# A change to a kernel

A Trainium2 kernel in Tile for eight cores. Each change is traced through the code before it is run; then its result is given, and at the end why.

## The inputs

From the reference program:

~~~python
D_MODEL = 1024
BATCH = 1
SEQ = 1024
DEPTH = 1
D_PLE = 256
D_FF = 2816
NH_M = 4
DV_M = D_MODEL // 8
DK_M = DV_M // 2
CHUNK_M = 64
CONV_W = 4
NH_F = 8
DH_F = D_MODEL // 16
Q_BLOCK = 128
D_MIX = NH_M * DV_M + NH_F * DH_F
IN_SIZES = (2 * NH_M * DK_M, NH_M * DV_M, NH_M * DV_M, 2 * NH_M,
            NH_F * DH_F, NH_F * DH_F, NH_F * DH_F, NH_F)
N_IN = sum(IN_SIZES)
EPS = 1e-6
MLSTM_F_BIAS = 3.0
FOX_F_BIAS = 2.0
kernel_name = "hymba_mlstm_fox_macaron"
_drawn_inputs = setup_float32
def setup_float32(seed: int = 0) -> dict:
    key = jax.random.key(0)
    ks = jax.random.split(key, 24)
    f32 = jnp.float32
    def nrm(k, shape, fan_in):
        return jax.random.normal(k, shape, f32) * fan_in ** -0.5
    def gain(k, n):
        return 1.0 + 0.02 * jax.random.normal(k, (DEPTH, n), f32)
    b_gates = jnp.concatenate(
        [0.1 * jax.random.normal(ks[9], (DEPTH, NH_M), f32),
         MLSTM_F_BIAS + 0.1 * jax.random.normal(ks[10], (DEPTH, NH_M), f32)], axis=-1)
    return {
        "x": jax.random.normal(ks[0], (BATCH, SEQ, D_MODEL), f32),
        "p": jax.random.normal(ks[1], (DEPTH, BATCH, SEQ, D_PLE), f32),
        "ffn1_norm": gain(ks[2], D_MODEL),
        "ffn1_w_gate": nrm(ks[3], (DEPTH, D_MODEL, D_FF), D_MODEL),
        "ffn1_w_up": nrm(ks[4], (DEPTH, D_MODEL, D_FF), D_MODEL),
        "ffn1_w_down": nrm(ks[5], (DEPTH, D_FF, D_MODEL), D_FF),
        "mix_norm": gain(ks[6], D_MODEL),
        "w_in": nrm(ks[7], (DEPTH, D_MODEL, N_IN), D_MODEL),
        "conv_qk": nrm(ks[8], (DEPTH, CONV_W, 2 * NH_M * DK_M), CONV_W),
        "b_mlstm_gates": b_gates,
        "b_fox_f": FOX_F_BIAS + 0.1 * jax.random.normal(ks[11], (DEPTH, NH_F), f32),
        "mlstm_out_norm": gain(ks[12], NH_M * DV_M),
        "fox_out_norm": gain(ks[13], NH_F * DH_F),
        "w_out": nrm(ks[14], (DEPTH, D_MIX, D_MODEL), D_MIX),
        "ffn2_norm": gain(ks[15], D_MODEL),
        "ffn2_w_gate": nrm(ks[16], (DEPTH, D_MODEL, D_FF), D_MODEL),
        "ffn2_w_up": nrm(ks[17], (DEPTH, D_MODEL, D_FF), D_MODEL),
        "ffn2_w_down": nrm(ks[18], (DEPTH, D_FF, D_MODEL), D_FF),
        "ple_gate_norm": gain(ks[19], D_MODEL),
        "w_ple_gate": nrm(ks[20], (DEPTH, D_MODEL, D_MODEL), D_MODEL),
        "w_ple_proj": nrm(ks[21], (DEPTH, D_PLE, D_MODEL), D_PLE),
        "ple_proj_norm": gain(ks[22], D_MODEL),
        "final_norm": 1.0 + 0.02 * jax.random.normal(ks[23], (D_MODEL,), f32),
    }
def setup_float32(seed=0):
    import zlib
    import numpy as np
    out = dict(_drawn_inputs(seed))
    spreads = {}
    factors = {'ffn1_norm': 5.541,
     'mix_norm': 2.888,
     'mlstm_out_norm': 58.832,
     'fox_out_norm': 35.842,
     'ffn2_norm': 8.0,
     'ple_gate_norm': 64.0,
     'ple_proj_norm': 60.92,
     'final_norm': 8.47}
    for name, (base, spread) in spreads.items():
        noise = np.random.default_rng([zlib.crc32(name.encode()), seed]).standard_normal(out[name].shape)
        drawn = base * np.exp(spread * noise) if base else spread * noise
        out[name] = __import__('jax').numpy.asarray(drawn.astype(out[name].dtype))
    for name, factor in factors.items():
        out[name] = (out[name] * factor).astype(out[name].dtype)
    return out
def setup_inputs():
    return {k: jnp.asarray(v).astype(jnp.bfloat16) for k, v in setup_float32(0).items()}
~~~

## The kernel

This version passes the check below.

~~~python
from contextlib import ExitStack
import concourse.bass as bass
from concourse import mybir
from concourse.libnrt import PhysicalAddress, get_dma_mask_from_physical
ACT = mybir.ActivationFunctionType
ALU = mybir.AluOpType
BF = mybir.dt.bfloat16
HF = mybir.dt.float16
F32 = mybir.dt.float32
AX = mybir.AxisListType
CHIP = [list(range(8))]
D = 1024
KT = D // 128
FF = 1408
FT = FF // 128
CHUNKS = ((0, 2), (2, 3), (5, 4), (9, 2))
EPS = 1e-6
NEG = -1.0e30
def input_shard_spec():
    eight = ("core_a", "core_b", "hbm")
    spec = {"fox_out_norm": (None, eight)}
    for f in ("ffn1", "ffn2"):
        spec[f + "_w_gate"] = (None, None, "hbm")
        spec[f + "_w_up"] = (None, None, "hbm")
        spec[f + "_w_down"] = (None, "hbm", None)
    return spec
def kernel(tc, ins, outs):
    nc = tc.nc
    with ExitStack() as ctx:
        ctx.enter_context(nc.allow_non_contiguous_dma(reason="small strided loads"))
        ctx.enter_context(nc.allow_low_precision("16-bit operands of fp32 accumulations"))
        Kernel(tc, nc, ins, outs[0], ctx).run()
class Kernel:
    def __init__(self, tc, nc, ins, out, ctx):
        self.tc, self.nc, self.ins, self.out = tc, nc, ins, out
        pool = lambda name, bufs: ctx.enter_context(tc.sbuf_pool(name=name, bufs=bufs))
        self.cst = pool("cst", 1)
        self.wts = pool("wts", 1)
        self.act = pool("act", 1)
        self.wk = pool("wk", 2)
        self.ps = ctx.enter_context(tc.psum_pool(name="ps", bufs=1))
    def bank(self, name, shape=(128, 512), dt=F32, tag="misc"):
        return self.ps.tile(list(shape), dt, name=name, tag=tag, bufs=2)
    def rstd(self, ssq, n, name, scale=1.0):
        nc = self.nc
        shape = list(ssq.shape)
        r = self.wk.tile(shape, F32, name=name, tag="rstd" + str(shape[1]))
        q = 1.0 / (scale * scale)
        nc.vector.tensor_scalar(out=r[:], in0=ssq, scalar1=q / n, scalar2=q * EPS, op0=ALU.mult, op1=ALU.add)
        nc.gpsimd.tensor_tensor(out=r[:], in0=r[:], in1=self.mhalf[:].broadcast_to(shape), op=ALU.pow)
        return r
    def row_rstd(self, h, name, hold=None):
        nc = self.nc
        if name == "nm1_r":
            sq = self.act.tile([128, D], BF, name=name + "_sq", tag="x1")
        else:
            sq = self.wk.tile([128, D], BF, name=name + "_sq", tag="sq", bufs=1)
        own = "N" if name == "nm1_r" else ""
        ssq = self.wk.tile([128, 2], F32, name=name + "_ssq", tag="ssq" + own)
        for n in range(2):
            sl = slice(n * 512, (n + 1) * 512)
            nc.scalar.activation(sq[:, sl], h[:, sl], ACT.Square, accum_out=ssq[:, n : n + 1])
        r = self.wk.tile([128, 1], F32, name=name, tag="rstd1" + own)
        i = nc.vector.scalar_tensor_tensor(out=r[:], in0=ssq[:, 0:1], scalar=D * EPS, in1=ssq[:, 1:2], op0=ALU.add, op1=ALU.add)
        if hold:
            self.after(i, hold)
        nc.gpsimd.tensor_tensor(out=r[:], in0=r[:], in1=self.mhalf[:], op=ALU.pow)
        return r
    def norm_T(self, h, gT, name, lat=2.0, hold=None, tag="misc"):
        nc = self.nc
        r = self.row_rstd(h, name + "_r", hold)
        dr = self.wk.tile([128, 128], HF, name=name + "_d", tag="diagN" if name == "nm1" else "diag")
        nc.vector.tensor_scalar(out=dr[:], in0=self.ident[:], scalar1=r[:], scalar2=D**0.5, op0=ALU.mult, op1=ALU.mult)
        yield 0.0, lat
        uT = self.act.tile([128, KT, 128], HF, name=name + "_T", tag="uTN" if name == "nm1" else "uT", bufs=1 if name == "nm1" else 2)
        g = gT[:].unsqueeze(2).broadcast_to([128, KT, 128])
        for n in range(2):
            pt = self.bank(name + "p", (128, 4, 128), tag=tag)
            for k in range(4):
                kk = n * 4 + k
                nc.tensor.matmul(pt[:, k, :], h[:, kk * 128 : (kk + 1) * 128], dr[:], start=True, stop=True)
            m = 4 - 2 * n
            self.mark[name] = nc.vector.tensor_tensor(out=uT[:, n * 4 : n * 4 + m, :], in0=pt[:, 0:m, :], in1=g[:, n * 4 : n * 4 + m, :], op=ALU.mult)
            for k in range(m, 4):
                nc.scalar.mul(uT[:, n * 4 + k, :], pt[:, k, :], gT[:, n * 4 + k : n * 4 + k + 1])
        yield 0.6, 0.8
        return uT
    def after(self, later, earlier):
        later, earlier = (getattr(i, "ins", i) for i in (later, earlier))
        info = mybir.DependencyInfo(mybir.DependencyClass.NoSync, mybir.DependencyReason.SCHED_ONLY)
        self.tc.add_manual_dep(later, earlier.name, info, reason="issue order")
    def pair_send(self, dst, src):
        tc = self.tc
        with tc.collective(replica_groups=CHIP, shared_outs=[dst], sems=1, alternate_barrier_sems=True) as cc:
            for arm in tc.SwitchCoreId([mybir.EngineType.Pool], n=128):
                me = int(arm)
                pa = PhysicalAddress.from_phys(me ^ 1)
                mask = get_dma_mask_from_physical(me, me ^ 1)
                cc.remote_dma(dst, src, remote_sem=cc.sems[0], pid=pa.pnc, routing_id=pa.rid, dma_engine_mask=mask)
            cc.wait_inc(cc.sems[0], 16, acquire=[dst], expected_ns=2500)
    def spread(self, dst, src, **pattern):
        tc = self.tc
        with tc.collective(replica_groups=CHIP, shared_outs=[dst], sems=1) as cc:
            inc = cc.remote_dma_broadcast_einops(dst, src, remote_sem=cc.sems[0], **pattern)
            cc.wait_inc(cc.sems[0], inc, acquire=[dst])
    def constants(self):
        nc = self.nc
        c = self.cst
        self.ident = c.tile([128, 128], HF, name="ident")
        nc.gpsimd.memset(self.ident[:], 1.0)
        nc.gpsimd.affine_select(out=self.ident[:], in_=self.ident[:], pattern=[[-1, 128]], compare_op=ALU.is_equal, fill=0.0, base=0, channel_multiplier=1)
        self.identq = c.tile([128, 128], HF, name="identq")
        nc.vector.tensor_scalar_mul(self.identq[:], self.ident[:], 1.0 / 16)
        self.mhalf = c.tile([128, 1], F32, name="mhalf")
        nc.gpsimd.memset(self.mhalf[:], -0.5)
        self.identb = c.tile([128, 128], BF, name="identb")
        nc.vector.tensor_copy(self.identb[:], self.ident[:])
        self.maskq = c.tile([128, 128], BF, name="maskq")
        nc.gpsimd.memset(self.maskq[:], 0.0)
        nc.gpsimd.affine_select(out=self.maskq[:], in_=self.maskq[:], pattern=[[-1, 128]], compare_op=ALU.is_ge, fill=NEG, base=0, channel_multiplier=1)
        self.maskT = c.tile([128, 4, 128], BF, name="maskT")
        nc.gpsimd.memset(self.maskT[:], 0.0)
        nc.gpsimd.affine_select(out=self.maskT[:], in_=self.maskT[:], pattern=[[0, 4], [1, 128]], compare_op=ALU.is_ge, fill=NEG, base=0, channel_multiplier=-1)
        self.neg8 = c.tile([128, 128], HF, name="neg8")
        nc.gpsimd.memset(self.neg8[:], -8.0)
    def core_constants(self):
        nc, ins, c = self.nc, self.ins, self.cst
        pid_f = c.tile([68, 1], F32, name="pidf")
        pid_h = c.tile([68, 1], F32, name="pidh")
        iota = c.tile([68, 16], F32, name="iota")
        nc.gpsimd.iota(iota[:], [[1, 16]], base=0, channel_multiplier=0, allow_small_or_imprecise_dtypes=True)
        tab = nc.dram_tensor("pid_tab", [68, 16], F32, kind="Internal")
        nc.sync.dma_start(out=tab[:, :], in_=iota[:])
        nc.sync.dma_start(out=pid_f[:], in_=tab[:, bass.ds(self.pid, 1)])
        nc.sync.dma_start(out=pid_h[:], in_=tab[:, bass.ds(self.pid // 2, 1)])
        row = c.tile([68, 1], F32, name="rowi")
        nc.gpsimd.iota(row[:], [[1, 1]], base=0, channel_multiplier=1, allow_small_or_imprecise_dtypes=True)
        self.sel = c.tile([68, 2, 4], HF, name="sel")
        for n, cols in enumerate((((pid_h, 0, 1.0), (pid_h, 32, 1.0), (pid_h, 64, 1.0), (pid_f, 4, -1.0)), ((pid_h, 0, 1.0), (pid_h, 0, -1.0), (pid_h, 0, -1.0), (pid_f, 4, -1.0)))):
            for i, (pidt, base, value) in enumerate(cols):
                t = self.sel[:, n, i : i + 1]
                nc.vector.tensor_scalar(out=t, in0=row[:], scalar1=-float(base), scalar2=pidt[:], op0=ALU.add, op1=ALU.is_equal)
                if value != 1.0:
                    nc.vector.tensor_scalar_mul(t, t, value)
        self.selC = c.tile([68, 128], HF, name="selC")
        nc.vector.tensor_scalar_mul(self.selC[:], self.sel[:, 0, 3:4].broadcast_to([68, 128]), 8.0)
        self.selG = c.tile([68, 2, 128], HF, name="selG")
        for n in range(2):
            nc.vector.tensor_scalar_mul(self.selG[:, n, :], self.sel[:, n, 2:3].broadcast_to([68, 128]), -1.0)
        conv = c.tile([128, 2, 4], BF, name="conv")
        nc.gpsimd.memset(conv[0:64, :, :], 0.0)
        src = ins["conv_qk"][0].rearrange("w c -> c w")
        h64 = (self.pid // 2) * 64
        nc.sync.dma_start(out=conv[64:128, 0, :], in_=src[bass.ds(h64, 64), :])
        nc.sync.dma_start(out=conv[64:128, 1, :], in_=src[bass.ds(h64 + 256, 64), :])
        convf = c.tile([128, 2, 4], F32, name="convf")
        nc.vector.tensor_copy(convf[:], conv[:])
        self.taps = c.tile([128, 2, 4, 128], BF, name="taps")
        nc.gpsimd.memset(self.taps[:], 0.0)
        for a in range(2):
            for j in range(4):
                nc.vector.tensor_scalar_mul(self.taps[64:128, a, j, a * 64 : a * 64 + 64], self.ident[64:128, 64:128], convf[64:128, a, j : j + 1])
        b = c.tile([36, 1], BF, name="gb")
        nc.gpsimd.memset(b[:], 0.0)
        bm, bf = ins["b_mlstm_gates"], ins["b_fox_f"]
        nc.sync.dma_start(out=b[0:4, :], in_=bm[:, 4:8].rearrange("o c -> c o"))
        nc.sync.dma_start(out=b[4:12, :], in_=bf[:, :].rearrange("o c -> c o"))
        nc.sync.dma_start(out=b[32:36, :], in_=bm[:, 0:4].rearrange("o c -> c o"))
        self.gbias = c.tile([36, 1], F32, name="gbias")
        nc.vector.tensor_copy(self.gbias[:], b[:])
        self.gm = c.tile([128, 512], BF, name="gm")
        self.gf = c.tile([128, 64], BF, name="gf")
    def gain(self, src, tag):
        g = self.cst.tile([128, D], BF, name="g_" + tag, tag="g_" + tag)
        self.nc.sync.dma_start(out=g[:], in_=src.partition_broadcast(128))
        return g
    def gain_T(self, name):
        b = self.cst.tile([128, KT], BF, name="gTb_" + name)
        self.nc.sync.dma_start(out=b[:], in_=self.ins[name][0].rearrange("(k p) -> p k", p=128))
        g = self.cst.tile([128, KT], F32, name="gT_" + name)
        self.nc.gpsimd.tensor_copy(g[:], b[:])
        return g
    def load(self, tag, src, shape, after=None):
        t = self.wts.tile(list(shape), BF, name=tag, tag=tag)
        n = -(-shape[1] * shape[2] // 2048)
        step = shape[1] // n
        for o in range(0, shape[1], step):
            e = min(o + step, shape[1])
            self.paced(self.nc.sync.dma_start(out=t[:, o:e, :], in_=src[:, o:e, :]), after)
        return t
    def paced(self, inst, after=None):
        inst = getattr(inst, "ins", inst)
        dep = mybir.DependencyInfo(mybir.DependencyClass.Sync, mybir.DependencyReason.DATA)
        if self.pace and len(self.bulk) >= 2:
            self.tc.add_manual_dep(inst, self.bulk[-2].name, dep, reason="paced load")
        if after is not None:
            self.tc.add_manual_dep(inst, getattr(after, "ins", after).name, dep, reason="load after exchange")
        self.bulk.append(inst)
    def ffn_load(self, f, after=(None,) * 4, extra=None):
        ins = self.ins
        wg, wu, wd = ins[f + "_w_gate"][0], ins[f + "_w_up"][0], ins[f + "_w_down"][0]
        w = {}
        for c, (j0, nj) in enumerate(CHUNKS):
            o, n = j0 * 128, nj * 128
            for nm, src in (("g", wg), ("u", wu)):
                w[nm, c] = self.load(f"w{nm}{c}", src[:, o : o + n].rearrange("(k p) c -> p k c", p=128), (128, KT, n), after[c])
            w["d", c] = self.load(f"wd{c}", wd[o : o + n, :].rearrange("(j p) c -> p j c", p=128), (128, nj, D), after[c])
            if c == 0 and extra:
                extra()
        return w
    def win_load(self):
        nc = self.nc
        src = self.ins["w_in"][0]
        rows = lambda ap: ap.rearrange("(k p) c -> p k c", p=128)
        h = self.hbm
        self.wgate = self.wts.tile([128, KT, 36], BF, name="wgate")
        nc.gpsimd.memset(self.wgate[:], 0.0)
        for o, n, at in ((1540, 4, 0), (3080, 8, 4), (1536, 4, 32)):
            nc.sync.dma_start(out=self.wgate[:, :, at : at + n], in_=rows(src[:, o : o + n]))
        self.win = {
            "f": self.load("win_f", rows(src[:, bass.ds(h * 512 + 1544, 512)]), (128, KT, 512)),
            "m": self.load("win_m", rows(src[:, bass.ds(h * 256, 256)]), (128, KT, 256)),
            "v": self.load("win_v", rows(src[:, bass.ds(h * 2056 + 512, 512)]), (128, KT, 512)),
        }
        self.core_constants()
        self.win["o"] = self.load("win_o", rows(src[:, 1024:1536]), (128, KT, 512))
        nc.sync.dma_start(out=self.gm[:], in_=self.ins["mlstm_out_norm"][0].partition_broadcast(128))
        nc.sync.dma_start(out=self.gf[:], in_=self.ins["fox_out_norm"][0].partition_broadcast(128))
    def halves(self, nm, tags, after=None):
        src = self.ins[nm][0]
        return [self.load(tags[n], src[:, n * 512 : (n + 1) * 512].rearrange("(k p) c -> p k c", p=128), (128, KT, 512), after) for n in range(2)]
    def ffn(self, f, w, uT, hold=()):
        nc = self.nc
        pd = [self.ps.tile([128, 512], F32, name=f"{f}pd{n}", tag=f"pd{n}", bufs=1) for n in range(2)]
        def chunk(j):
            c = next(i for i, (o, n) in enumerate(CHUNKS) if o <= j < o + n)
            return c, j - CHUNKS[c][0]
        def down(j, act):
            c, jj = chunk(j)
            for n in range(2):
                nc.tensor.matmul(pd[n][:], act[:], w["d", c][:, jj, n * 512 : (n + 1) * 512], start=(j == 0), stop=(j == FT - 1))
        prev = []
        for j in range(FT):
            c, jj = chunk(j)
            pg = self.bank(f"{f}pg", (128, 2, 128), tag="pg")
            for half, nm in enumerate("gu"):
                for k in range(KT):
                    nc.tensor.matmul(pg[:, half, :], w[nm, c][:, k, jj * 128 : (jj + 1) * 128], uT[:, k, :], start=(k == 0), stop=(k == KT - 1))
            if len(prev) == 2:
                down(*prev.pop(0))
            t = self.wk.tile([128, 128], F32, name=f"{f}t", tag="fft")
            nc.scalar.activation(t[:], pg[:, 0, :], ACT.Tanh, scale=0.5)
            s = self.wk.tile([128, 128], F32, name=f"{f}s", tag="ffs", bufs=1)
            i = nc.vector.scalar_tensor_tensor(out=s[:], in0=t[:], scalar=1.0, in1=pg[:, 0, :], op0=ALU.add, op1=ALU.mult)
            for first, mark in hold:
                if j >= first:
                    self.after(i, self.mark[mark])
            a = self.wk.tile([128, 128], HF, name=f"{f}a", tag="ffa", bufs=3)
            nc.vector.scalar_tensor_tensor(out=a[:], in0=s[:], scalar=1.0 / 32, in1=pg[:, 1, :], op0=ALU.mult, op1=ALU.mult)
            prev.append((j, a))
            yield 1.6, 0.0, 1
        for p in prev:
            down(*p)
        return pd
    def ffn_reduce(self, f, pd, h_in, h):
        nc = self.nc
        send = self.act.tile([128, D], HF, name=f + "send", tag="send")
        recv = self.act.tile([128, D], HF, name=f + "recv", tag="recv")
        nc.vector.tensor_scalar_mul(send[:, 0:512], pd[0][:], 8.0)
        nc.scalar.mul(send[:, 512:1024], pd[1][:], 8.0)
        self.pair_send(recv[:], send[:])
        for n in range(2):
            sl = slice(n * 512, (n + 1) * 512)
            nc.vector.scalar_tensor_tensor(out=h[:, sl], in0=pd[n][:], scalar=8.0, in1=h_in[:, sl], op0=ALU.mult, op1=ALU.add)
        yield 0.4, 3.5
        for n in range(2):
            sl = slice(n * 512, (n + 1) * 512)
            self.mark[f] = nc.vector.tensor_tensor(out=h[:, sl], in0=h[:, sl], in1=recv[:, sl], op=ALU.add)
    def project(self, ph, uT, tag):
        nc, a = self.nc, self.act
        pgt = self.bank("pgt", (36, 128), tag=tag)
        for k in range(KT):
            nc.tensor.matmul(pgt[:], self.wgate[:, k, :], uT[:, k, :], start=(k == 0), stop=(k == KT - 1))
        ab = a.tile([12, 128], F32, name="ab", tag="abka")
        gl = a.tile([36, 128], F32, name="gl")
        nc.vector.tensor_scalar(out=gl[:], in0=pgt[:], scalar1=self.gbias[:], scalar2=None, op0=ALU.add)
        send = a.tile([128, 8, 192], HF, name="zsend", tag="zsend")
        recv = a.tile([128, 8, 192], HF, name="zrecv", tag=f"zrecv{ph}")
        pz = self.bank("pzf", (128, 4, 128), tag=tag)
        for t in range(4):
            for k in range(KT):
                nc.tensor.matmul(pz[:, t, :], self.win["f"][:, k, t * 128 : (t + 1) * 128], uT[:, k, :], start=(k == 0), stop=(k == KT - 1))
        dst = send[0:64, :, 0:128].rearrange("p (t two) c -> p t two c", two=2)
        nc.vector.tensor_copy(dst[:, :, 0, :], pz[0:64, :, :])
        nc.scalar.copy(dst[:, :, 1, :], pz[64:128, :, :])
        nc.scalar.activation(ab[:], gl[0:12, :], ACT.Abs)
        nc.scalar.activation(ab[:], ab[:], ACT.Exp, scale=-1.0)
        nc.scalar.activation(ab[:], ab[:], ACT.Ln, bias=1.0)
        pz = self.bank("pzm", (128, 2, 128), tag=tag)
        for t in range(2):
            for k in range(KT):
                nc.tensor.matmul(pz[:, t, :], self.win["m"][:, k, t * 128 : (t + 1) * 128], uT[:, k, :], start=(k == 0), stop=(k == KT - 1))
        dst = send[64:128, :, 0:128].rearrange("p (t hh two) c -> p t hh two c", t=2, two=2)
        for hh in range(2):
            i = pz[hh * 64 : hh * 64 + 64, :, :].unsqueeze(2).broadcast_to([64, 2, 2, 128])
            nc.vector.tensor_copy(dst[:, :, hh, :, :], i)
        nc.vector.scalar_tensor_tensor(out=gl[0:12, :], in0=gl[0:12, :], scalar=0.0, in1=ab[:], op0=ALU.min, op1=ALU.subtract)
        gr = self.rows
        nc.vector.tensor_tensor_scan(gr[0:12, :], gl[0:12, :], self.zer[0:12, 0:1].broadcast_to([12, 128]), 0.0, ALU.add, ALU.add)
        nc.vector.tensor_tensor(out=gr[32:36, :], in0=gl[32:36, :], in1=gr[0:4, :], op=ALU.subtract)
        nc.vector.tensor_tensor_scan(gr[64:68, :], gr[32:36, :], gr[32:36, :], -3.0e38, ALU.max, ALU.max)
        gp = a.tile([68, 2, 128], HF, name="gp")
        nc.vector.tensor_copy(gp[:, 0, :], gr[:])
        nc.vector.tensor_tensor(out=gp[:, 1, :], in0=gr[:], in1=gp[:, 0, :], op=ALU.subtract)
        gall = a.tile([68, 8, 2, 128], HF, name="gall", tag="gall")
        yield 4.0, 0.0
        pn = self.bank("pzv", tag=tag)
        for k in range(KT):
            nc.tensor.matmul(pn[:], uT[:, k, :], self.win["v"][:, k, :], start=(k == 0), stop=(k == KT - 1))
        src = pn[:].rearrange("p (s c) -> p s c", s=8)
        sent = nc.scalar.copy(send[:, :, 128:192], src)
        with self.tc.collective(replica_groups=CHIP, shared_outs=[gall[:], recv[:]], sems=1) as cc:
            inc = cc.remote_dma_broadcast_einops(gall[:].rearrange("p s a c -> p s (a c)"), gp[:].rearrange("p a c -> p (a c)"), remote_sem=cc.sems[0], repeat="R p c -> S p R c")
            inc += cc.remote_dma_broadcast_einops(recv[:], send[:], remote_sem=cc.sems[0], rearrange="R p S c -> S p R c")
            cc.wait_inc(cc.sems[0], inc, acquire=[gall[:], recv[:]])
        yield 1.8, 0.0
        po = self.bank("pzo", tag=tag)
        for k in range(KT):
            nc.tensor.matmul(po[:], uT[:, k, :], self.win["o"][:, k, :], start=(k == 0), stop=(k == KT - 1))
        t = self.wk.tile([128, 512], F32, name="to", tag="w512")
        i = nc.scalar.activation(t[:], po[:], ACT.Tanh, scale=0.5)
        self.after(i, sent)
        go = a.tile([128, 512], HF, name="go", tag=f"go{ph}")
        i = nc.vector.tensor_scalar(out=t[:], in0=t[:], scalar1=0.5, scalar2=0.5, op0=ALU.mult, op1=ALU.add)
        if ph:
            self.after(i, self.mark["ymr", 0])
        nc.vector.tensor_tensor(out=go[:], in0=t[:], in1=self.gm[:], op=ALU.mult)
        yield 1.8, 0.0
        return recv, go, gall
    def gates(self, ph, gall):
        nc, a = self.nc, self.act
        b0 = ph * 4
        g = gall[:].rearrange("p (s two) a c -> p s two a c", two=2)[:, :, 0, :, :]
        ends = a.tile([68, 4], F32, name="ends")
        nc.vector.tensor_tensor(out=ends[:], in0=g[:, :, 0, 127], in1=g[:, :, 1, 127], op=ALU.add)
        O = self.O
        nc.vector.tensor_tensor_scan(O[:, b0 + 1 : b0 + 5], ends[:], self.zer[0:68, :], O[:, b0 : b0 + 1], ALU.add, ALU.add)
        oh = a.tile([68, 2, 4], HF, name="oh")
        nc.vector.tensor_copy(oh[:, 0, :], O[:, b0 : b0 + 4])
        self.mark["oh", ph] = nc.vector.tensor_tensor(out=oh[:, 1, :], in0=O[:, b0 : b0 + 4], in1=oh[:, 0, :], op=ALU.subtract)
        def select(out, pairs):
            for i, (l, r) in enumerate(pairs):
                nc.tensor.matmul(out, l, r, start=(i == 0), stop=(i == len(pairs) - 1))
        offs = lambda i: oh[:, i, :].unsqueeze(2).broadcast_to([68, 4, 128])
        pc = self.bank("pcol", (128, 4, 4), tag="s1")
        for j in range(4):
            select(pc[:, j, :], [(g[:, j, i, :], self.sel[:, 0, :]) for i in range(2)] + [(oh[:, i, j : j + 1].broadcast_to([68, 128]), self.sel[:, 1, :]) for i in range(2)])
        pg = self.bank("pgb", (128, 4, 128), tag="s1")
        select(pg[:], [(self.selG[:, 0, :], g[:, :, i, :]) for i in range(2)] + [(self.selG[:, 1, :], offs(i)) for i in range(2)])
        col = self.col[:, b0 : b0 + 4, :]
        negR = self.negR
        nc.vector.tensor_copy(col, pc[:])
        i = nc.vector.tensor_tensor_scan(negR[:, b0 + 1 : b0 + 5], pg[:, :, 127], self.zer[:], negR[:, b0 : b0 + 1], ALU.min, ALU.min)
        if ph:
            self.after(i, self.mark["ymr", 0])
        E = a.tile([128, 4, 128], F32, name="E", tag="E")
        for j in range(4):
            i = nc.vector.scalar_tensor_tensor(out=E[:, j, :], in0=pg[:, j, :], scalar=negR[:, b0 + j : b0 + j + 1], in1=self.maskT[:, 0, :], op0=ALU.min, op1=ALU.add)
            if ph:
                self.after(i, self.mark["yT", 0])
        nc.vector.scalar_tensor_tensor(out=col[:, :, 2], in0=negR[:, b0 : b0 + 4], scalar=-1.0, in1=col[:, :, 2], op0=ALU.mult, op1=ALU.max)
        pb = self.bank("pcb", (128, 4, 128), tag="s1")
        select(pb[:], [(self.selC[:], g[:, :, i, :]) for i in range(2)] + [(self.selC[:], offs(i)) for i in range(2)])
        cb = a.tile([128, 512], F32, name="cb", tag=f"cb{ph}")
        nc.scalar.copy(cb[:], pb[:].rearrange("p j c -> p (j c)"))
        self.cb.append(cb)
        for j in range(4):
            nc.scalar.activation(E[:, j, :], E[:, j, :], ACT.Exp, bias=col[:, j, 1:2])
        yield 2.0, 0.0
        return E
    def conv(self, ph, recv):
        nc, a = self.nc, self.act
        pcv = self.bank("pconv", (128, 4, 128), tag="s1")
        block = lambda r, ab: r[64:128, :, 0:128].rearrange("p (j two) c -> p j two c", two=2)[:, :, ab, :]
        ops = []
        for ab in range(2):
            cur = block(recv, ab)
            for d in range(4):
                tap = self.taps[64:128, ab, 3 - d, :]
                ops.append((pcv[:, :, d:128], tap, cur[:, :, 0 : 128 - d]))
                if d:
                    ops.append((pcv[:, 1:4, 0:d], tap, cur[:, 0:3, 128 - d : 128]))
                    if ph:
                        ops.append((pcv[:, 0, 0:d], tap, block(self.zrecv[0], ab)[:, 3, 128 - d : 128]))
        for i, (o, l, r) in enumerate(ops):
            nc.tensor.matmul(o, l, r, start=(i == 0), stop=(i == len(ops) - 1))
        th = self.wk.tile([128, 512], F32, name="th", tag="w512")
        pf = pcv[:].rearrange("p j c -> p (j c)")
        nc.scalar.activation(th[:], pf, ACT.Tanh, scale=0.5)
        qm = a.tile([64, 512], BF, name="qm")
        km = a.tile([64, 512], BF, name="km")
        i = nc.vector.scalar_tensor_tensor(out=km[:], in0=th[64:128, :], scalar=1.0, in1=pf[64:128, :], op0=ALU.add, op1=ALU.mult)
        if ph:
            self.after(i, self.mark["ym", 0])
        nc.vector.scalar_tensor_tensor(out=qm[:], in0=th[0:64, :], scalar=1.0, in1=pf[0:64, :], op0=ALU.add, op1=ALU.mult)
        yield 2.2, 0.0
        return qm, km
    def mlstm(self, ph, recv, qm, km, E, sendY):
        nc, a = self.nc, self.act
        b0 = ph * 4
        F, W, G = (self.col[:, b0 : b0 + 4, i] for i in range(3))
        negR = self.negR
        ex = a.tile([128, 4, 4], F32, name="ex")
        nc.vector.tensor_tensor(out=ex[:, 0, :], in0=W, in1=negR[:, b0 + 1 : b0 + 5], op=ALU.add)
        nc.vector.scalar_tensor_tensor(out=ex[:, 1, :], in0=G, scalar=-1.0, in1=negR[:, b0 : b0 + 4], op0=ALU.mult, op1=ALU.subtract)
        nc.vector.scalar_tensor_tensor(out=ex[:, 2, :], in0=F, scalar=-1.0, in1=G, op0=ALU.mult, op1=ALU.subtract)
        nc.vector.tensor_tensor(out=ex[:, 3, :], in0=negR[:, b0 + 1 : b0 + 5], in1=negR[:, b0 : b0 + 4], op=ALU.subtract)
        nc.scalar.activation(ex[:], ex[:], ACT.Exp)
        nc.vector.tensor_scalar_mul(ex[:, 1, :], ex[:, 1, :], 1.0 / 32)
        va = a.tile([128, 4, 65], HF, name="va")
        nc.gpsimd.memset(va[:, :, 64:65], 1.0)
        nc.gpsimd.tensor_copy(va[:, :, 0:64], recv[:, :, 128:192].rearrange("p (j two) c -> p j two c", two=2)[:, :, 0, :])
        yield 0.0, 0.4
        pk = self.bank("pk", (128, 4, 64), BF)
        for j in range(4):
            nc.tensor.transpose(pk[:, j, :], km[:, j * 128 : (j + 1) * 128], self.identb[0:64, 0:64])
        ka = a.tile([128, 4, 64], BF, name="ka", tag="abka")
        nc.vector.tensor_tensor(out=ka[:], in0=pk[:], in1=ex[:, 0, :].unsqueeze(2).broadcast_to([128, 4, 64]), op=ALU.mult)
        pst = self.bank("pst")
        for j in range(4):
            sl = slice(j * 128, (j + 1) * 128)
            nc.tensor.matmul(pst[:, sl], km[:, sl], qm[:, sl], start=True, stop=True)
        PT = a.tile([128, 512], BF, name="PT")
        nc.vector.scalar_tensor_tensor(out=PT[:], in0=pst[:], scalar=1.0 / 32, in1=E[:].rearrange("p j c -> p (j c)"), op0=ALU.mult, op1=ALU.mult)
        yield 0.8, 0.4
        n = 4 if ph == 0 else 3
        pu = self.bank("pu", (64, 4, 65))
        for j in range(n):
            nc.tensor.matmul(pu[:, j, :], ka[:, j, :], va[:, j, :], start=True, stop=True)
        C, Cb = self.C, self.Cb
        for j in range(n):
            if b0 + j == 0:
                nc.vector.tensor_copy(C[:, 0, :], pu[:, 0, :])
            else:
                nc.vector.scalar_tensor_tensor(out=C[:, b0 + j, :], in0=C[:, b0 + j - 1, :], scalar=ex[0:64, 3, j : j + 1], in1=pu[:, j, :], op0=ALU.mult, op1=ALU.add)
        nc.vector.tensor_copy(Cb[:, b0 : b0 + n, :], C[:, b0 : b0 + n, :])
        yield 0.3, 0.6
        pi = self.bank("pi", (128, 4, 65))
        for j in range(4):
            nc.tensor.matmul(pi[:, j, :], PT[:, j * 128 : (j + 1) * 128], va[:, j, :], start=True, stop=True)
        pq = self.bank("pq", (128, 4, 65))
        j0 = 1 - ph
        for j in range(j0, 4):
            nc.tensor.matmul(pq[:, j, :], qm[:, j * 128 : (j + 1) * 128], Cb[:, b0 + j - 1, :], start=True, stop=True)
        num = a.tile([128, 4, 65], F32, name="num")
        if j0:
            nc.vector.tensor_copy(num[:, 0, :], pi[:, 0, :])
        wi = ex[:, 1, j0:4].unsqueeze(2).broadcast_to([128, 4 - j0, 65])
        nc.vector.tensor_tensor(out=num[:, j0:4, :], in0=pq[:, j0:4, :], in1=wi, op=ALU.mult)
        nc.vector.tensor_tensor(out=num[:, j0:4, :], in0=num[:, j0:4, :], in1=pi[:, j0:4, :], op=ALU.add)
        den = a.tile([128, 4], F32, name="den")
        nc.vector.scalar_tensor_tensor(out=den[:], in0=num[:, :, 64], scalar=-1.0, in1=num[:, :, 64], op0=ALU.mult, op1=ALU.max)
        nc.vector.tensor_tensor(out=den[:], in0=den[:], in1=ex[:, 2, :], op=ALU.max)
        nc.vector.reciprocal(den[:], den[:])
        h = a.tile([128, 4, 64], F32, name="hm", tag="hm")
        nc.vector.tensor_tensor(out=h[:], in0=num[:, :, 0:64], in1=den[:].unsqueeze(2).broadcast_to([128, 4, 64]), op=ALU.mult)
        sq = a.tile([128, 4, 64], HF, name="hsq", tag="hsq")
        nc.vector.scalar_tensor_tensor(out=sq[:], in0=h[:], scalar=1.0 / 128, in1=h[:], op0=ALU.mult, op1=ALU.mult)
        ssq = a.tile([128, 4, 1], F32, name="hssq")
        nc.vector.tensor_reduce(ssq[:, :, 0], sq[:], AX.X, ALU.add)
        two = lambda ap, c: ap.unsqueeze(2).broadcast_to([128, 4, 2, c])
        sy = sendY[1][:].rearrange("p (j two) c -> p j two c", two=2)
        nc.vector.tensor_copy(sy[:, :, :, 64:65], two(ssq[:], 1))
        nc.vector.tensor_tensor(out=sy[:, :, :, 65:66], in0=two(ssq[:], 1), in1=sy[:, :, :, 64:65], op=ALU.subtract)
        nc.scalar.copy(sy[:, :, :, 0:64], two(h[:], 64))
        yield 0.7, 0.0
    def fox(self, ph, recv, sendY):
        nc, a = self.nc, self.act
        b0 = ph * 4
        qk = lambda r, ab: r[0:64, :, 0:128].rearrange("p (j two) c -> p j two c", two=2)[:, :, ab, :]
        q = qk(recv, 0)
        nc.gpsimd.tensor_copy(self.vf[:, b0 : b0 + 4, 0:64], recv[:, :, 128:192].rearrange("p (j two) c -> p j two c", two=2)[:, :, 1, :])
        mp = a.tile([128, 4, 2], F32, name="mp")
        dg = a.tile([128, 4, 128], HF, name="dg")
        for i in range(4):
            for part in range(ph + 1):
                nb = i + 1 if part == ph else 4
                S = self.bank("S", tag="s1")
                s = nc.tensor.matmul(S[:, 0 : nb * 128], q[:, i, :], qk(self.zrecv[part], 1)[:, 0:nb, :], start=True, stop=part < ph)
                if ph:
                    self.after(s, self.mark["pw", 0])
                if part == ph:
                    nc.tensor.matmul(S[:, i * 128 : nb * 128], self.identb[:], self.maskq[:], start=False, stop=True)
                junk = self.wk.tile([128, 512], BF, name="junk", tag="junk", bufs=1)
                nc.vector.tensor_tensor_reduce(out=junk[:, 0 : nb * 128], in0=S[:, 0 : nb * 128], in1=self.cb[part][:, 0 : nb * 128], scale=0.125, scalar=-3.0e38, op0=ALU.add, op1=ALU.max, accum_out=mp[:, i, part : part + 1])
            m = mp[:, i, 0:1]
            if ph:
                nc.vector.tensor_tensor(out=m, in0=m, in1=mp[:, i, 1:2], op=ALU.max)
            self.mark["dg", ph] = nc.vector.tensor_scalar_mul(dg[:, i, :], self.ident[:], m)
            yield (0.6, 0.5) if ph else (0.4, 0.0)
        n_all = b0 + 4
        offs, tot = [], 0
        for j in range(n_all):
            offs.append(tot)
            tot += (4 - max(0, j - b0)) * 128
        P = a.tile([128, 3328], HF, name="P", tag="P")
        for j in range(n_all):
            i0 = max(0, j - b0)
            w = (4 - i0) * 128
            S = self.bank("ST", tag="s1")
            k = qk(self.zrecv[j // 4], 1)[:, j % 4, :]
            nc.tensor.matmul(S[:, 0:w], k, q[:, i0:4, :], start=True, stop=False)
            if j >= b0:
                nc.tensor.matmul(S[:, 0:128], self.identb[:], self.maskT[:, 0, :], start=False, stop=False)
            nc.tensor.matmul(S[:, 0:w], self.neg8[:], dg[:, i0:4, :], start=False, stop=True)
            nc.scalar.activation(P[:, offs[j] : offs[j] + w], S[:, 0:w], ACT.Exp, bias=self.col[:, j, 3:4], scale=0.125)
            yield 0.5, 0.1
        yield 0.0, 0.6
        po = self.bank("po", (128, 4, 65), tag="s1")
        for i in range(4):
            last = b0 + i
            for j in range(last + 1):
                o = offs[j] + (i - max(0, j - b0)) * 128
                nc.tensor.matmul(po[:, i, :], P[:, o : o + 128], self.vf[:, j, :], start=(j == 0), stop=(j == last))
        rs = a.tile([128, 4], F32, name="rs")
        nc.vector.reciprocal(rs[:], po[:, :, 64])
        o = a.tile([128, 4, 64], F32, name="of", tag="hm")
        nc.vector.tensor_tensor(out=o[:], in0=po[:, :, 0:64], in1=rs[:].unsqueeze(2).broadcast_to([128, 4, 64]), op=ALU.mult)
        sq = a.tile([128, 4, 64], HF, name="osq", tag="hsq")
        nc.vector.scalar_tensor_tensor(out=sq[:], in0=o[:], scalar=1.0 / 64, in1=o[:], op0=ALU.mult, op1=ALU.mult)
        ssq = a.tile([128, 4], F32, name="ossq")
        nc.vector.tensor_reduce(ssq[:], sq[:], AX.X, ALU.add)
        nc.vector.tensor_tensor(out=o[:], in0=o[:], in1=self.gf[:].unsqueeze(1).broadcast_to([128, 4, 64]), op=ALU.mult)
        r = self.rstd(ssq[:], 1, "or")
        sy = sendY[0][:].rearrange("p (j two) c -> p j two c", two=2)
        two = lambda ap: ap.unsqueeze(2).broadcast_to([128, 4, 2, 64])
        nc.vector.tensor_tensor(out=sy[:, :, :, 0:64], in0=two(o[:]), in1=r[:].unsqueeze(2).unsqueeze(3).broadcast_to([128, 4, 2, 64]), op=ALU.mult)
        yield (1.4 if ph else 0.7), 0.0
    def mix_out(self, ph, sendY, go, h):
        nc, a = self.nc, self.act
        yf = a.tile([128, 8, 64], HF, name="recvF")
        rm = a.tile([128, 8, 68], HF, name="recvM")
        tc = self.tc
        with tc.collective(replica_groups=CHIP, shared_outs=[yf[:], rm[:]], sems=1) as cc:
            inc = sum(cc.remote_dma_broadcast_einops(d[:], s[:], remote_sem=cc.sems[0], rearrange="R p S c -> S p R c") for d, s in ((yf, sendY[0]), (rm, sendY[1])))
            cc.wait_inc(cc.sems[0], inc, acquire=[yf[:], rm[:]])
        yield 0.0, 3.5
        ssq = a.tile([128, 4], F32, name="yssq")
        nc.vector.tensor_reduce(ssq[:], rm[:, :, 64:66].rearrange("p (h two) o -> p h two o", two=2), AX.XY, ALU.add)
        ym = a.tile([128, 4, 128], HF, name="ym")
        self.mark["ym", ph] = nc.vector.tensor_tensor(out=ym[:].rearrange("p h (two c) -> p (h two) c", two=2), in0=rm[:, :, 0:64], in1=go[:].rearrange("p (s c) -> p s c", s=8), op=ALU.mult)
        r = self.rstd(ssq[:], 1, "yr")
        self.mark["ymr", ph] = nc.vector.tensor_tensor(out=ym[:], in0=ym[:], in1=r[:].unsqueeze(2).broadcast_to([128, 4, 128]), op=ALU.mult)
        yield 0.0, 1.5
        yT = a.tile([128, KT, 128], HF, name="yT")
        for n in (1, 0):
            pt = self.bank("yTp", (128, 4, 128), HF)
            for k in range(4):
                nc.tensor.transpose(pt[:, k, :], yf[:, 2 * k : 2 * k + 2, :] if n else ym[:, k, :], self.ident[:])
            if n:
                nc.scalar.copy(yT[:, 4:8, :], pt[:])
            else:
                self.mark["yT", ph] = nc.vector.tensor_copy(yT[:, 0:4, :], pt[:])
        yield 0.6, 0.6
        for n in range(2):
            pw = self.bank("pw")
            for k in (4, 5, 6, 7, 0, 1, 2, 3):
                self.mark["pw", ph] = nc.tensor.matmul(pw[:], yT[:, k, :], self.wout[n][:, k, :], start=(k == 4), stop=(k == 3))
            sl = slice(n * 512, (n + 1) * 512)
            nc.vector.tensor_tensor(out=h[:, sl], in0=pw[:], in1=h[:, sl], op=ALU.add)
        yield 3.5, 0.5
    def ple(self, ph, g, wp, pr):
        nc, a = self.nc, self.act
        pt = self.bank("ppT", (128, 2, 128), BF)
        for k in range(2):
            nc.tensor.transpose(pt[:, k, :], pr[:, k * 128 : (k + 1) * 128], self.identb[:])
        pT = self.wk.tile([128, 2, 128], BF, name="pT_sb", tag="pT", bufs=1)
        nc.vector.tensor_copy(pT[:], pt[:])
        pleh = a.tile([128, D], HF, name="pleh", tag=f"x{ph}")
        sq = self.wk.tile([128, D], BF, name="plesq", tag="sq", bufs=1)
        ssq = a.tile([128, 2], F32, name="plessq")
        for n in range(2):
            sl = slice(n * 512, (n + 1) * 512)
            pp = self.bank("pple")
            for k in range(2):
                nc.tensor.matmul(pp[:], pT[:, k, :], wp[:, k, sl], start=(k == 0), stop=(k == 1))
            nc.scalar.activation(sq[:, sl], pp[:], ACT.Square, accum_out=ssq[:, n : n + 1])
            nc.vector.tensor_tensor(out=pleh[:, sl], in0=pp[:], in1=g[:, sl], op=ALU.mult)
        s1 = a.tile([128, 1], F32, name="ples1")
        nc.vector.tensor_tensor(out=s1[:], in0=ssq[:, 0:1], in1=ssq[:, 1:2], op=ALU.add)
        r = self.rstd(s1[:], D, "pler", 0.5)
        nc.vector.tensor_scalar_mul(pleh[:], pleh[:], r[:])
        yield 1.0, 0.0
        return pleh
    def gate_norm(self, ph, h, gg):
        nc, a = self.nc, self.act
        r = self.row_rstd(h, f"n3{ph}_r")
        nc.vector.tensor_scalar_mul(r[:], r[:], 256.0)
        uT = a.tile([128, KT, 128], HF, name=f"n3{ph}_T", tag="uT", bufs=2)
        g = gg[:].unsqueeze(2).broadcast_to([128, KT, 128])
        for n in range(2):
            pt = self.bank(f"n3{ph}p", (128, 4, 128))
            for k in range(4):
                kk = n * 4 + k
                nc.tensor.matmul(pt[:, k, :], h[:, kk * 128 : (kk + 1) * 128], self.identq[:], start=True, stop=True)
            m = 4 - 2 * n
            nc.vector.tensor_tensor(out=uT[:, n * 4 : n * 4 + m, :], in0=pt[:, 0:m, :], in1=g[:, n * 4 : n * 4 + m, :], op=ALU.mult)
            for k in range(m, 4):
                nc.scalar.mul(uT[:, n * 4 + k, :], pt[:, k, :], gg[:, n * 4 + k : n * 4 + k + 1])
        yield 0.6, 0.8
        return uT, r
    def finish(self, ph, h, uT, r, pleh, gfin, tag):
        nc = self.nc
        ssq = self.wk.tile([128, 3], F32, name=f"n4{ph}_ssq", tag="ssq3")
        sq = self.wk.tile([128, D], BF, name=f"n4{ph}_sq", tag="sq", bufs=1)
        for i, (o, w) in enumerate(((0, 512), (512, 256), (768, 256))):
            n, c = o // 512, o % 512
            pw = self.bank("pgate", tag=tag)
            for k in range(KT):
                nc.tensor.matmul(pw[:, 0:w], uT[:, k, :], self.wple[n][:, k, c : c + w], start=(k == 0), stop=(k == KT - 1))
            sl = slice(o, o + w)
            t = self.wk.tile([128, 512], F32, name="tg", tag="w512")
            nc.scalar.activation(t[:, 0:w], pw[:, 0:w], ACT.Tanh, scale=r[:])
            nc.vector.scalar_tensor_tensor(out=t[:, 0:w], in0=t[:, 0:w], scalar=1.0, in1=pleh[:, sl], op0=ALU.add, op1=ALU.mult)
            nc.vector.tensor_tensor(out=h[:, sl], in0=t[:, 0:w], in1=h[:, sl], op=ALU.add)
            nc.scalar.activation(sq[:, sl], h[:, sl], ACT.Square, accum_out=ssq[:, i : i + 1])
            if i == 1:
                nc.vector.scalar_tensor_tensor(out=ssq[:, 0:1], in0=ssq[:, 0:1], scalar=D * EPS, in1=ssq[:, 1:2], op0=ALU.add, op1=ALU.add)
            yield w / 256, 0.0
        rf = self.wk.tile([128, 1], F32, name=f"n4{ph}_r", tag="rstd1")
        nc.vector.tensor_tensor(out=rf[:], in0=ssq[:, 0:1], in1=ssq[:, 2:3], op=ALU.add)
        nc.gpsimd.tensor_tensor(out=rf[:], in0=rf[:], in1=self.mhalf[:], op=ALU.pow)
        o = [self.wk.tile([128, 256], BF, name=f"o{i}", tag=f"o{i}", bufs=1) for i in range(2)]
        every = self.wts.tile([128, 2, 8, 256], BF, name=f"every{ph}", tag="win_o" if ph else "wout0")
        for i in range(2):
            cols = bass.ds(self.vhbm * 512 + i * 256, 256)
            nc.vector.scalar_tensor_tensor(out=o[i][:], in0=h[:, cols], scalar=rf[:], in1=gfin[:, cols], op0=ALU.mult, op1=ALU.mult)
        with self.tc.collective(replica_groups=CHIP, shared_outs=[every[:, 0], every[:, 1]], sems=2) as cc:
            inc = [cc.remote_dma_broadcast_einops(every[:, i], o[i][:], remote_sem=cc.sems[i], repeat="R p c -> S p R c") for i in range(2)]
            for i in range(2):
                cc.wait_inc(cc.sems[i], inc[i], acquire=[every[:, i]])
        for i in range(2):
            dst = self.out[0, ph * 512 : ph * 512 + 512, :].rearrange("(r p) (two n c) -> p r two n c", p=128, two=2, n=2)
            src = every[:, i].rearrange("p (r two) c -> p r two c", two=2)
            for two in range(2):
                nc.sync.dma_start(out=dst[:, :, two, i, :], in_=src[:, :, two, :])
        yield 0.0, 0.0
    def run(self):
        nc, ins, a, c = self.nc, self.ins, self.act, self.cst
        self.bulk, self.pace = [], False
        self.mark = {}
        self.pid = nc.sync.partition_id()
        self.hbm = self.pid % 2
        pair = self.pid // 2
        self.vhbm = nc.vector.partition_id() % 2
        x = []
        for ph in range(2):
            x.append(a.tile([128, D], BF, name=f"x{ph}", tag=f"x{ph}"))
        rows = lambda t, ph: t[bass.ds(pair * 128 + ph * 512, 128), :]
        nc.sync.dma_start(out=x[0][:], in_=rows(ins["x"][0], 0))
        self.constants()
        gain_g1 = self.gain_T("ffn1_norm")
        w1 = self.ffn_load("ffn1", extra=lambda: nc.sync.dma_start(out=x[1][:], in_=rows(ins["x"][0], 1)))
        g1, gmix = gain_g1, self.gain_T("mix_norm")
        self.pace = True
        self.win_load()
        g2, gg = (self.gain_T(n) for n in ("ffn2_norm", "ple_gate_norm"))
        self.rows = a.tile([68, 128], F32, name="rows")
        nc.gpsimd.memset(self.rows[:], 0.0)
        self.zer = c.tile([128, 4], F32, name="zer")
        nc.gpsimd.memset(self.zer[:], 0.0)
        self.col = a.tile([128, 8, 4], F32, name="col")
        self.negR = a.tile([128, 9], F32, name="negR")
        nc.gpsimd.memset(self.negR[:, 0:1], 0.0)
        self.O = a.tile([68, 9], F32, name="O")
        nc.gpsimd.memset(self.O[:], 0.0)
        self.C = a.tile([64, 7, 65], F32, name="C")
        self.Cb = a.tile([64, 7, 65], BF, name="Cb")
        self.vf = a.tile([128, 8, 65], HF, name="vf")
        nc.gpsimd.memset(self.vf[:, :, 64:65], 1.0)
        self.cb, self.zrecv = [], []
        h = [a.tile([128, D], HF, name=f"h{ph}", tag=f"h{ph}") for ph in range(2)]
        state = {}
        def ffn1(ph):
            hold = ((4, "ffn10"),) if ph else ()
            pd = yield from self.ffn("ffn1", w1, state["n1", ph], hold)
            yield from self.ffn_reduce(f"ffn1{ph}", pd, x[ph], h[ph])
        def n1(ph):
            state["n1", ph] = yield from self.norm_T(x[ph], g1, f"n1{ph}", hold=self.mark["n10"] if ph else None)
        def z(ph):
            tag = "pg" if ph else "misc"
            uT = yield from self.norm_T(h[ph], gmix, f"nm{ph}", hold=self.mark["dg", 0] if ph else None, tag=tag)
            state["z", ph] = yield from self.project(ph, uT, tag)
            self.zrecv.append(state["z", ph][0])
        def mixer(ph):
            recv, go, gall = state["z", ph]
            sy = a.tile([128, 8, 64], HF, name="sendF", tag=f"sendF{ph}"), a.tile([128, 8, 68], HF, name="sendM", tag=f"sendM{ph}")
            nc.vector.memset(sy[1][:, :, 66:68], 0.0)
            state["y", ph] = sy, go
            qm, km = yield from self.conv(ph, recv)
            E = yield from self.gates(ph, gall)
            state["mix", ph] = qm, km, E
        def heads(ph):
            recv, sy = state["z", ph][0], state["y", ph][0]
            yield self.mlstm(ph, recv, *state["mix", ph], sy)
            yield from self.fox(ph, recv, sy)
        def mix_out(ph):
            yield from self.mix_out(ph, *state["y", ph], h[ph])
        def n2(ph):
            state["n2", ph] = yield from self.norm_T(h[ph], g2, f"n2{ph}", hold=None if ph else self.mark["oh", 1])
        def ple():
            state["pleh"] = []
            for ph in range(2):
                pr = a.tile([128, 256], BF, name="prow", tag=f"prow{ph}")
                nc.sync.dma_start(out=pr[:], in_=rows(ins["p"][0, 0], ph))
                p = yield from self.ple(ph, state["gp"], state["wp"], pr)
                state["pleh"].append(p)
            state["gfin"] = self.gain(ins["final_norm"][:], "a")
            nc.vector.tensor_scalar_mul(state["gfin"][:], state["gfin"][:], D**0.5)
        def ffn2(ph):
            pd = yield from self.ffn("ffn2", state["w2"], state["n2", ph], () if ph else ((0, ("oh", 1)), (6, ("ym", 1))))
            yield from self.ffn_reduce(f"ffn2{ph}", pd, h[ph], h[ph])
        def n3(ph):
            state["n3", ph] = yield from self.gate_norm(ph, h[ph], gg)
        def finish(ph):
            yield from self.finish(ph, h[ph], *state["n3", ph], state["pleh"][ph], state["gfin"], "misc" if ph else "s1")
        interleave(n1(0))
        interleave(n1(1))
        interleave(ffn1(0))
        interleave(z(0))
        interleave(ffn1(1))
        self.wout = self.halves("w_out", ("wout0", "wout1"))
        state["w2"] = self.ffn_load("ffn2")
        state["gp"] = self.gain(ins["ple_proj_norm"][0], "a")
        interleave(mixer(0))
        interleave(heads(0))
        interleave(mix_out(0))
        interleave(z(1))
        state["wp"] = self.load("win_m", ins["w_ple_proj"][0].rearrange("(k p) c -> p k c", p=128), (128, 2, D))
        self.wple = self.halves("w_ple_gate", ("win_f", "win_v"))
        interleave(mixer(1))
        interleave(n2(0))
        interleave(heads(1))
        interleave(ple())
        interleave(mix_out(1))
        interleave(n2(1))
        interleave(ffn2(0))
        interleave(n3(0))
        interleave(ffn2(1))
        interleave(n3(1))
        interleave(finish(0))
        interleave(finish(1))
def interleave(*chains):
    now = 0.0
    live = [[0.0, 0, float(i), c] for i, c in enumerate(chains)]
    while live:
        ready = [e for e in live if e[0] <= now]
        if not ready:
            now = min(e[0] for e in live)
            continue
        e = min(ready, key=lambda e: (e[1], e[2]))
        try:
            step = next(e[3])
        except StopIteration:
            live.remove(e)
            continue
        if not isinstance(step, tuple):
            live.append([now, 0, e[2] - 0.1, step])
            continue
        cost, lat, *rank = step
        now += cost
        e[0], e[1] = now + lat, rank[0] if rank else 0
~~~

## The check

Each version is built for the chip and then run in the instruction-level simulator with its race detector on. The run must end, and the outputs must be finite and agree with the reference within bounds. A version can fail by a data race, a semaphore race, a deadlock, NaN or inf, wrong values, a read of memory that it has not written, or a refusal by the build. The simulator fills memory that was never written with NaN and refuses most reads of bytes that still belong to an earlier tile. Tile gives a tile its slot at its first write; tiles of one tag take their slots in the order in which the code first writes them, while other ready work may be reordered; a deadlock over slots is found when the kernel is built.

## Change 1, to the kernel above

~~~diff
--- before.py
+++ after.py
@@ -1,7 +1,7 @@
 from contextlib import ExitStack
 import concourse.bass as bass
 from concourse import mybir
-from concourse.libnrt import PhysicalAddress, get_dma_mask_from_physical
+from concourse.libnrt import PhysicalAddress, get_dma_mask_from_physical, logical_to_physical_core_id
 ACT = mybir.ActivationFunctionType
 ALU = mybir.AluOpType
 BF = mybir.dt.bfloat16
@@ -98,6 +98,22 @@
                 mask = get_dma_mask_from_physical(me, me ^ 1)
                 cc.remote_dma(dst, src, remote_sem=cc.sems[0], pid=pa.pnc, routing_id=pa.rid, dma_engine_mask=mask)
             cc.wait_inc(cc.sems[0], 16, acquire=[dst], expected_ns=2500)
+    def gather(self, every, o):
+        tc, nc = self.tc, self.nc
+        for i in range(2):
+            nc.scalar.copy(every[:, i, 0, :], o[i][:])
+        with tc.collective(replica_groups=CHIP, shared_outs=[every[:, 0], every[:, 1]], sems=2, alternate_barrier_sems=True) as cc:
+            for arm in tc.SwitchCoreId([mybir.EngineType.Pool], n=128):
+                rank = arm.logical % 8
+                if rank:
+                    root = PhysicalAddress.from_phys(logical_to_physical_core_id(arm.logical - rank))
+                    mask = get_dma_mask_from_physical(int(arm), root.phys)
+                    for i in range(2):
+                        cc.remote_dma(every[:, i, rank, :], o[i][:], remote_sem=cc.sems[i], pid=root.pnc, routing_id=root.rid, dma_engine_mask=mask)
+                else:
+                    cc.wait_entry_barrier(synchronizes=[])
+                    for i in range(2):
+                        cc.wait_inc(cc.sems[i], 7 * 16, acquire=[every[:, i]], expected_ns=1500)
     def spread(self, dst, src, **pattern):
         tc = self.tc
         with tc.collective(replica_groups=CHIP, shared_outs=[dst], sems=1) as cc:
@@ -635,15 +651,13 @@
         for i in range(2):
             cols = bass.ds(self.vhbm * 512 + i * 256, 256)
             nc.vector.scalar_tensor_tensor(out=o[i][:], in0=h[:, cols], scalar=rf[:], in1=gfin[:, cols], op0=ALU.mult, op1=ALU.mult)
-        with self.tc.collective(replica_groups=CHIP, shared_outs=[every[:, 0], every[:, 1]], sems=2) as cc:
-            inc = [cc.remote_dma_broadcast_einops(every[:, i], o[i][:], remote_sem=cc.sems[i], repeat="R p c -> S p R c") for i in range(2)]
+        self.gather(every, o)
+        dst = self.out[0, ph * 512 : ph * 512 + 512, :].rearrange("(r p) (two n c) -> p r two n c", p=128, two=2, n=2)
+        with self.tc.If(self.pid == 0):
             for i in range(2):
-                cc.wait_inc(cc.sems[i], inc[i], acquire=[every[:, i]])
-        for i in range(2):
-            dst = self.out[0, ph * 512 : ph * 512 + 512, :].rearrange("(r p) (two n c) -> p r two n c", p=128, two=2, n=2)
-            src = every[:, i].rearrange("p (r two) c -> p r two c", two=2)
-            for two in range(2):
-                nc.sync.dma_start(out=dst[:, :, two, i, :], in_=src[:, :, two, :])
+                src = every[:, i].rearrange("p (r two) c -> p r two c", two=2)
+                for two in range(2):
+                    nc.sync.dma_start(out=dst[:, :, two, i, :], in_=src[:, :, two, :])
         yield 0.0, 0.0
     def run(self):
         nc, ins, a, c = self.nc, self.ins, self.act, self.cst
~~~

### Trace

1. Hunks in order.
- Import: adds `logical_to_physical_core_id`.
- New method `gather(every, o)`: two ScalarE copies into `every[:, i, 0, :]`, then one collective with two semaphores and `alternate_barrier_sems=True`. Ranks 1 to 7 send `o[i]` to the root's `every[:, i, rank, :]`; rank 0 waits for the entry barrier and then for `7 * 16` on each semaphore.
- `finish`: the eight-way broadcast and its two waits go. `self.gather(every, o)` replaces them, and the four output DMAs move under `self.tc.If(self.pid == 0)`. Tags `win_o`, `wout0`, `o0` and `o1` keep their shapes.

2. Slot numbering. The removed `repeat="R p c -> S p R c"` put sender R at `every[:, i, R, :]`. The read splits `(r two)`, so sender 5 is r = 2, two = 1. Its rows come from `pair = self.pid // 2` = 2 and its columns from `self.vhbm * 512` = 512. The new target index is `rank = arm.logical % 8`, which is 5 for logical core 5. For i = 1 its source covers columns 768 to 1023, and `dst[:, :, 1, 1, :]` names 512 + 256 to 1023. Slot 0 is core 0's own. The mapping holds for ranks 0, 5 and 7.

3. Root address. For logical 5, `arm.logical - rank` is 0, and `logical_to_physical_core_id(0)` gives the physical root for `from_phys`. The mask takes `int(arm)` and `root.phys`. `pair_send` gives the same function the pair `me, me ^ 1` with `me = int(arm)`, so both arguments are physical here as well. No logical number is passed as a physical one.

4. Is the root's own part present? `nc.scalar.copy(every[:, i, 0, :], o[i][:])` runs on every core. Its input is the bf16 `o[i]`, [128, 256], written just before by `nc.vector.scalar_tensor_tensor(out=o[i][:], ...)`. Its output is an SBUF slice of the same shape and dtype, legal on ScalarE. Tile tracks that read after write. On ranks 1 to 7 the copy fills a slot that nobody reads, which is harmless.

5. Can a remote write land before the root's slot is free? `every0` takes tag `wout0`, whose earlier holder is read by the matmuls of `mix_out`. `every1` takes `win_o`, read by the `pzo` projections. The copy is now the first local write and has to wait for the slot. The collective names `every[:, 0]` and `every[:, 1]` as `shared_outs`, which overlap the copied bytes, so entry is ordered behind the copy. Senders act inside a collective with an entry barrier over `CHIP`. A sender therefore cannot write until the root has reached that entry, with its slot released and its copy made.

6. Does the root pass the barrier without sending? In `pair_send` every core issues a remote DMA, which passes through entry. The root issues none, and the added `cc.wait_entry_barrier(synchronizes=[])` takes that place before the waits. All eight cores thus consume the entry barrier once per gather. The alternating barrier semaphores keep a fast core's phase-1 arrival off the semaphore that phase 0 uses. The method's internals are not printed; the printed arms show no core that skips entry.

7. Semaphore counts. Each remote DMA in `pair_send` is matched by a wait of 16. Here seven senders each make one transfer per i, so the root's `cc.sems[i]` reaches 7 × 16 = 112, the value waited for. The Trainium skill's DMA page warns that an intermediate count does not say which bytes landed when transfers share a semaphore. The wait here is for the full total, so no subset of six senders can meet it. Half 0 and half 1 have separate semaphores. On ranks 1 to 7 no increment arrives and no wait stands, so nothing there hangs.

8. Can phase-1 increments mix with phase 0 at the root? Phase 1 is another collective with its own entry barrier. The root reaches that entry on Pool after the phase-0 waits in its arm, and senders hold back until then. No phase-1 increment can satisfy a phase-0 wait.

9. Source reuse. Tags `o0` and `o1` have one slot each. The phase-1 write of `o[0]` on a sender must follow the phase-0 remote read. The removed code had the same need, and its incoming waits counted arrivals from others; they did not prove the local send done. The `remote_dma` names `o[i][:]` as source, so Tile holds an access for the release of that tile. Non-root arms losing their `wait_inc` therefore removes no protection of `o`.

10. Output reads at the root. `acquire=[every[:, i]]` makes the waits the producer of the bytes read by `nc.sync.dma_start(..., in_=src[:, :, two, :])`. All eight slots are covered: 1 to 7 by remote writes, 0 by the copy. On ranks 1 to 7, slots 1 to 7 stay unwritten, and the `If` keeps the DMAs from reading them there. No unwritten SBUF read follows.

11. The condition. `self.pid = nc.sync.partition_id()` lives on the sync engine, and the body holds only `nc.sync.dma_start`, so value and body share an engine. Whether an `If` draws in other engines is not shown. Comparing a runtime value is the documented form of the block. The four DMAs per phase write disjoint `two`, `i` regions, and rows 0 to 511 or 512 to 1023 by phase, so no write overlap arises.

12. Do cores 1 to 7 owe an output? They no longer write `self.out`, while the earlier version wrote the full tensor on every core. No output sharding is printed. The lines that collect the result, from one core or from all, are left out. If all eight copies are compared, seven remain unwritten and would show as NaN. The printed code cannot settle this; the rest of the change is consistently built for an output taken from logical core 0.

13. Space and precision. `every` keeps 2 × 8 × 256 × 2 = 8192 bytes per partition, and no new tile appears. The bf16 to bf16 copy changes no value.

14. Weighing. The riskiest new access is the remote write into the root's `every`, closed by the shared-output entry barrier with the root's `wait_entry_barrier`, and by the 112 count before the read. The remaining doubt is the output left unwritten on seven cores (NaN if collected), followed by the builder's handling of the conditional block. No printed line turns either into a certain failure, so a pass is the likelier forecast.

Verdict before the run: it passes the check (chance of passing: 60 in 100).

### Result

The version deadlocked.

~~~text
concourse.bass_interp.DeadlockException: Deadlock detected!
 Core 6 deadlocked waiting for Sem109 (DMAHOSTGEN0_88), sem=104 is_ge 112 in instruction I-9659
 Core 6 deadlocked waiting for Sem97 (barrier_Pool_Activation_PE_DVE_SP_release), sem=0 is_ge 1 in instruction I-7204
~~~

## Why change 1 failed

Another version passed the same check. Against the failing version:

~~~diff
--- before.py
+++ after.py
@@ -105,15 +105,17 @@
         with tc.collective(replica_groups=CHIP, shared_outs=[every[:, 0], every[:, 1]], sems=2, alternate_barrier_sems=True) as cc:
             for arm in tc.SwitchCoreId([mybir.EngineType.Pool], n=128):
                 rank = arm.logical % 8
+                core = lambda r: logical_to_physical_core_id(arm.logical - rank + r)
+                masks = [get_dma_mask_from_physical(core(r), core(0)) for r in range(1, 8)]
                 if rank:
-                    root = PhysicalAddress.from_phys(logical_to_physical_core_id(arm.logical - rank))
-                    mask = get_dma_mask_from_physical(int(arm), root.phys)
+                    root = PhysicalAddress.from_phys(core(0))
+                    mask = masks[rank - 1]
                     for i in range(2):
                         cc.remote_dma(every[:, i, rank, :], o[i][:], remote_sem=cc.sems[i], pid=root.pnc, routing_id=root.rid, dma_engine_mask=mask)
                 else:
                     cc.wait_entry_barrier(synchronizes=[])
                     for i in range(2):
-                        cc.wait_inc(cc.sems[i], 7 * 16, acquire=[every[:, i]], expected_ns=1500)
+                        cc.wait_inc(cc.sems[i], sum(m.bit_count() for m in masks), acquire=[every[:, i]], expected_ns=1500)
     def spread(self, dst, src, **pattern):
         tc = self.tc
         with tc.collective(replica_groups=CHIP, shared_outs=[dst], sems=1) as cc:
~~~

The root announces a count that never arrives. `gather` has `cc.wait_inc(cc.sems[i], 7 * 16, ...)`, which is 112. Each sender passes `dma_engine_mask=mask`, with the mask from `get_dma_mask_from_physical(int(arm), root.phys)`. The message shows `sem=104 is_ge 112`. Which masks are short, and by how much each, is not printed.

In `gather`, `wait_inc` itself executes nothing. On the root, a dependent of `acquire=[every[:, i]]` carries the wait for that count, such as an output DMA; the printed wait is on core 6, and I-9659 is not identified. Its `Sem97` barrier wait is likely a consequence.

The deciding rule comes from the repair and the message: a masked remote transfer adds one per mask bit. The repair's `sum(m.bit_count() for m in masks)` announces exactly what the senders post, so it cures the count. In the passing kernel 16 stands as an announced count only in `pair_send`, for the neighbour `me ^ 1`, and broadcasts return their own `inc`.

The Trainium skill says participating engines each post +1, but that a DMA still reaches 16; it says nothing of masks, and the message disagrees with 16 for these. An unreachable count would likely hang a chip too; not run.

The trace in hindsight. Step 7 went wrong: "each makes one transfer per i, so the root's `cc.sems[i]` reaches 7 × 16 = 112". It carried the 16 from `pair_send`, whose only route is `me` to `me ^ 1`, to seven routes ending at one root. Step 3 had examined the mask only for physical numbering and never asked how many engines it names. The printed line passes a mask computed per route beside a constant; that should have raised the question whether the constant holds for other routes.

Step 7's "no wait stands" on ranks 1 to 7 is false as well. A dependent after the join of the arms waits for the largest count announced in any arm, and the join pads the arms that announced less up to it.

Step 12's doubt, output on seven cores, was no fault for this check: the passing version keeps the same `If` and passes.

To carry over. When a remote DMA with an engine mask is sent along new routes, derive the announced count from each sender's mask instead of reusing the 16 proven only for a neighbour pair.
